# A change to a kernel

A Trainium2 kernel in raw Bass for eight cores. Each change is traced through the code before it is run; then its result is given, and at the end why.

## The inputs

From the reference program:

~~~python
D_MODEL = 1024
BATCH = 4
SEQ = 8192
DEPTH = 1
D_FF = 2816
D_CONV = D_MODEL // 2
D_POOL = D_MODEL - D_CONV
CONV_WIDTH = 31
POOL_WINDOWS = (2, 4, 8, 16)
N_POOL_GROUPS = len(POOL_WINDOWS)
POOL_GROUP = D_POOL // N_POOL_GROUPS
D_IN = 2 * D_CONV + D_POOL
RMS_EPS = 1e-6
LN_EPS = 1e-5
FFN_RES_WEIGHT = 0.5
def setup_inputs(seed: int = 0) -> dict:
    key = jax.random.key(seed)
    ks = jax.random.split(key, 24)
    f32 = jnp.float32
    def nrm(k, shape, fan_in):
        return jax.random.normal(k, shape, f32) * (fan_in ** -0.5)
    def gain(k, n):
        return 1.0 + 0.02 * jax.random.normal(k, (n,), f32)
    def bias(k, n):
        return 0.02 * jax.random.normal(k, (n,), f32)
    return {
        "x": jax.random.normal(ks[0], (BATCH, SEQ, D_MODEL), f32),
        "ffn1_norm": gain(ks[1], D_MODEL),
        "ffn1_w_gate": nrm(ks[2], (D_MODEL, D_FF), D_MODEL),
        "ffn1_w_up": nrm(ks[3], (D_MODEL, D_FF), D_MODEL),
        "ffn1_w_down": nrm(ks[4], (D_FF, D_MODEL), D_FF),
        "mix_norm": gain(ks[5], D_MODEL),
        "w_in": nrm(ks[6], (D_MODEL, D_IN), D_MODEL),
        "conv_dw": nrm(ks[7], (CONV_WIDTH, D_CONV), CONV_WIDTH),
        "conv_dw_b": bias(ks[8], D_CONV),
        "conv_ln_g": gain(ks[9], D_CONV),
        "conv_ln_b": bias(ks[10], D_CONV),
        "conv_pw": nrm(ks[11], (D_CONV, D_CONV), D_CONV),
        "pool_w": nrm(ks[12], (N_POOL_GROUPS, POOL_GROUP, POOL_GROUP), POOL_GROUP),
        "pool_scale": gain(ks[13], D_POOL),
        "w_out": nrm(ks[14], (D_CONV + D_POOL, D_MODEL), D_CONV + D_POOL),
        "ffn2_norm": gain(ks[15], D_MODEL),
        "ffn2_w_gate": nrm(ks[16], (D_MODEL, D_FF), D_MODEL),
        "ffn2_w_up": nrm(ks[17], (D_MODEL, D_FF), D_MODEL),
        "ffn2_w_down": nrm(ks[18], (D_FF, D_MODEL), D_FF),
        "final_norm": gain(ks[19], D_MODEL),
    }
~~~

## The kernel

This version passes the check below. Parts that the changes do not touch are left out, as marked.

~~~python
import numpy as np
import concourse.bass as bass
import concourse.mybir as mybir
from concourse.bass_utils import run_bass_kernel_spmd
F32 = mybir.dt.float32
BF16 = mybir.dt.bfloat16
AF = mybir.ActivationFunctionType
ALU = mybir.AluOpType
D_MODEL = 1024
D_FF = 2816
D_CONV = 512
CONV_W = 31
KC = 8
FCH = 11
CC = 4
HALO = 32
SUBW = 512
TT = 1024
NSLOT = 6
NBANK = 8
NTMP = 3
NSQ = 3
NX = 3
NFIRST = 4
RMS_EPS = 1e-6
LN_EPS = 1e-5
PH = 4
TP = SUBW // PH
HT = HALO // PH
GR = 16
LAG = 9
CG = LAG * 128
V_FFN1, V_MIX, V_FFN2, V_FIN = 0, 8, 16, 24
V_NORM = (V_FFN1, V_MIX, V_FFN2, V_FIN)
V_CB, V_LNG, V_LNB, V_PSC = 32, 48, 64, 80
NV = 84
A, B, H = 0, 1, 2
SUB_N = (SUBW, SUBW, HALO)
GROUPS = ((0, 4), (4, 4), (8, 3))
class Once:
    def __init__(self, eng):
        self.eng, self.got = eng, {}
    def wait_ge(self, s, v):
        if self.got.get(s.name, 0) < v:
            self.got[s.name] = v
            self.eng.wait_ge(s, v)
def schedule(nt):
    out = []
    def sq(j, n, s, c0, c1):
        for c in range(c0, c1):
            out.append(("sq", j, n, s, c))
    def ffn(j, f, subs, hooks):
        if f == 0 and j == 0:
            blocks = GROUPS
        else:
            blocks = ((0, 8), (8, 3))
        def up(s, fc):
            out.append(("up", j, f, s, fc))
            behind(("up", s, fc))
        def behind(key):
            for st in hooks.get(key, ()):
                if st[0] == "sq":
                    sq(*st[1:])
                else:
                    out.append(st)
        for c0, nf in blocks:
            for s in subs:
                for fc in range(c0, c0 + nf):
                    up(s, fc)
        for dg in range(2):
            for s in subs:
                for dl in range(4):
                    out.append(("down", j, f, s, 0, dg * 4 + dl))
        for g0, nf in GROUPS:
            for s in subs:
                for fi in range(nf):
                    up(s, FCH + g0 + fi)
        for s in subs:
            for dc in range(KC):
                out.append(("down", j, f, s, 1, dc))
                if dc > 0:
                    sq(j, 1 if f == 0 else 3, s, dc - 1, dc)
                behind(("down", s, dc))
            sq(j, 1 if f == 0 else 3, s, KC - 1, KC)
    for j in range(nt):
        subs = (A, B, H) if j == 0 else (A, B)
        hooks = {("down", B, 0): [("norm", j, 1, A)], ("down", B, 1): [("h", j, 1, A)]}
        if j == 0:
            for s in subs:
                out.append(("load", 0, s))
            sq(0, 0, A, 0, KC)
            out.append(("norm", 0, 0, A))
            out.append(("h", 0, 0, A))
            hooks[("up", A, 3)] = [("sq", 0, 0, B, 0, KC), ("norm", 0, 0, B), ("h", 0, 0, B)]
            hooks[("up", B, 0)] = [("sq", 0, 0, H, 0, KC)]
            hooks[("up", B, 2)] = [("norm", 0, 0, H)]
            hooks[("up", B, 3)] = [("h", 0, 0, H)]
            hooks[("down", H, 0)] = [("norm", 0, 1, B)]
            hooks[("down", H, 1)] = [("h", 0, 1, B)]
        else:
            hooks[("up", A, 0)] = [("norm", j - 1, 3, B)]
            hooks[("up", A, 1)] = [("out", j - 1, B)]
            hooks[("up", A, 4)] = [("sq", j, 0, B, 0, 4)]
            hooks[("up", A, 5)] = [("sq", j, 0, B, 4, KC)]
            hooks[("up", A, 6)] = [("norm", j, 0, B), ("h", j, 0, B)]
        ffn(j, 0, subs, hooks)
        def ag(s, c):
            out.append(("ag", j, s, c))
        def p(s, c):
            out.append(("p", j, s, c))
        last = H if j == 0 else B
        ag(A, 0)
        ag(A, 1)
        out.append(("rl", j, A, 0))
        out.append(("norm", j, 1, last))
        ag(A, 2)
        out.append(("h", j, 1, last))
        ag(A, 3)
        out.append(("rl", j, A, 1))
        for c in range(CC):
            p(A, c)
        if j == 0:
            for c in range(CC):
                ag(H, c)
            out.append(("rl", j, H, 0))
            for c in range(CC):
# ... lines 127 to 157 left out
        out.append(("yr", j, A, 3))
        out.append(("tree", j, B))
        if j == 0:
            for half in range(2):
# ... lines 162 to 165 left out
        out.append(("conv", j, B, 1))
        out.append(("evac", j, B, 0))
        out.append(("evac", j, B, 1))
        for dc in range(4):
            out.append(("wq", j, A, dc))
        for dc in range(KC):
            out.append(("wo", j, A, dc))
            if dc in (1, 2):
                out.append(("st", j, B, dc - 1))
            if dc > 0:
                sq(j, 2, A, dc - 1, dc)
        sq(j, 2, A, KC - 1, KC)
        out.append(("conv", j, B, 2))
        out.append(("conv", j, B, 3))
        out.append(("norm", j, 2, A))
        out.append(("evac", j, B, 2))
        out.append(("evac", j, B, 3))
        out.append(("h", j, 2, A))
        wo_b = [("wq", j, B, dc) for dc in range(4)]
        for dc in range(KC):
            wo_b.append(("wo", j, B, dc))
            if dc > 0:
                wo_b.append(("sq", j, 2, B, dc - 1, dc))
        wo_b.append(("sq", j, 2, B, KC - 1, KC))
        if j + 1 < nt:
            wo_b.append(("load", j + 1, A))
        hooks = {("up", A, 1): [("st", j, B, 2), ("st", j, B, 3), ("lna", j, B)],
                 ("up", A, 2): [("lnq", j, B, 0), ("yw", j, B, 0)],
                 ("up", A, 3): [("lnq", j, B, 1), ("yw", j, B, 1), ("yr", j, B, 0)],
                 ("up", A, 4): [("lnq", j, B, 2), ("yw", j, B, 2), ("yr", j, B, 1), ("lnq", j, B, 3), ("yw", j, B, 3),
                                ("yr", j, B, 2), ("yr", j, B, 3)],
                 ("up", A, 5): wo_b,
                 ("up", A, 6): [("norm", j, 2, B), ("h", j, 2, B)],
                 ("down", B, 0): [("norm", j, 3, A)], ("down", B, 1): [("out", j, A)]}
        if j + 1 < nt:
            for c in range(KC):
                hooks[("up", A if c < 4 else B, FCH + c % 4)] = [("sq", j + 1, 0, A, c, c + 1)]
            hooks[("up", A, FCH + 5)] = [("norm", j + 1, 0, A)]
            hooks[("up", A, 2 * FCH - 1)] = [("h", j + 1, 0, A)]
            hooks[("down", B, 1)].append(("load", j + 1, B))
        ffn(j, 1, (A, B), hooks)
    out.append(("norm", nt - 1, 3, B))
    out.append(("out", nt - 1, B))
    return out
def bank_table(steps):
    tab = {}
    turns = [0] * NBANK
    held = set()
    at = 0
    def give(lab, hold=False):
        nonlocal at
        while at in held:
            at = (at + 1) % NBANK
        tab[lab] = (at, turns[at])
        turns[at] += 1
        if hold:
            held.add(at)
        at = (at + 1) % NBANK
    for st in steps:
        kind = st[0]
        if kind == "up":
            give(("gate",) + st[1:])
            give(("upm",) + st[1:])
        elif kind == "ag":
            give(("a",) + st[1:])
            give(("g",) + st[1:])
        elif kind == "conv":
            give(st, hold=True)
        elif kind == "evac":
            held.discard(tab[("conv",) + st[1:]][0])
        elif kind == "st" and st[3] == 0:
            give(st[:3], hold=True)
        elif kind == "lna":
            held.discard(tab[("st",) + st[1:]][0])
        elif kind == "wq":
            give(("wo",) + st[1:], hold=True)
        elif kind == "wo":
            if st in tab:
                held.discard(tab[st][0])
            else:
                give(st)
        elif kind in ("norm", "down", "p", "fold"):
            give(st)
    return tab
def weight_order(nt):
    out = []
    for j in range(nt):
        for f in (0, 1):
            last = H if j == 0 and f == 0 else B
            nm = ("ffn1", "ffn2")[f]
            for half in range(2):
# ... lines 257 to 280 left out
def build_program(nt=4):
    TOK = nt * TT
    nc = bass.Bass("TRN2", target_bir_lowering=False)
    def din(name, shape):
        return nc.dram_tensor(name, list(shape), F32, kind="ExternalInput").ap()
# ... lines 286 to 290 left out
    W = {}
# ... lines 292 to 299 left out
    outT_d = nc.dram_tensor("outT", [D_MODEL, TOK], F32, kind="ExternalOutput").ap()
    wkeep_d = {}
    for key, name, _, nk, _, ncols, _ in weight_order(1):
        if name is not None and key[0] not in ("pw", "wr"):
            wkeep_d[key[:1] + key[2:]] = nc.dram_tensor("keep_" + "_".join(str(i) for i in key[:1] + key[2:]),
                                                        [128, nk * ncols], BF16, kind="Internal").ap()
    u_d = [nc.dram_tensor(f"u_move{s}", [CC, 128, HALO if s == H else SUBW], BF16, kind="Internal").ap() for s in range(3)]
    y_d = [nc.dram_tensor(f"y_move{s}", [CC, 128, CC * TP], BF16, kind="Internal").ap() for s in range(2)]
    wfold_d = nc.dram_tensor("wfold", [2, 128, 8 * 512], BF16, kind="Internal").ap()
# ... lines 309 to 317 left out
    tmpf = [sb(f"tmpf{i}", [128, SUBW], F32) for i in range(NTMP)]
# ... lines 319 to 323 left out
    bones = sb("bones_sb", [128, 128], BF16)
# ... lines 325 to 329 left out
    bank = [nc.alloc_psum_tensor(f"bank{i}", [128, SUBW], F32) for i in range(NBANK)]
    act = [actT[:, s * FCH * SUBW:(s + 1) * FCH * SUBW].rearrange("p (k c) -> p k c", k=FCH) for s in range(2)]
    PW = 4 + 2 * TP
# ... lines 333 to 344 left out
    def spare(j):
        flat = xbuf[(2 * j + 2) % NX][:].rearrange("p k c -> p (k c)").bitcast(BF16)
        n = CC * SUBW
        v = [flat[:, i * n:(i + 1) * n].rearrange("p (k c) -> p k c", k=CC) for i in range(4)]
        return v[0:2], [i.rearrange("p f (k t) -> p f k t", k=CC) for i in v[2:4]]
    def mixed_of(j, s):
        return spare(j)[0][s]
    def y_of(j, s):
        return spare(j)[1][s]
# ... lines 354 to 363 left out
    bank_full = [sem(f"bank_full{i}") for i in range(NBANK)]
# ... lines 365 to 371 left out
    const_ready = sem("const_ready")
# ... lines 373 to 382 left out
    csq_done = sem("csq_done")
    st_used = sem("st_used")
# ... lines 385 to 389 left out
    tree = sem("tree")
    mixed_done = sem("mixed_done")
    hist_done = sem("hist_done")
    w_kept = [sem(f"w_kept{i}") for i in range(NSLOT)]
    wf_out = [sem(f"wf_out{i}") for i in range(2)]
    steps = schedule(nt)
    BANK = bank_table(steps)
    worder = weight_order(nt)
    WN = {w[0]: n for n, w in enumerate(worder)}
    W_COUNT = []
# ... lines 400 to 404 left out
    WQ = {st for st in steps if st[0] == "wq"}
    KEPT = {}
# ... lines 407 to 412 left out
    NORM = {st[1:]: i for i, st in enumerate(norms)}
    TMP = {}
    for st in steps:
        if st[0] in ("up", "ag", "evac"):
            TMP[st] = len(TMP)
    tmp_labels = list(TMP)
    HN = {st[1:]: i for i, st in enumerate(st for st in steps if st[0] == "h")}
    FIN = {st[1:]: i for i, st in enumerate(st for st in steps if st[0] == "out")}
    def half_no(j, s):
        return 2 * j + s
    def sq_sums(i, c):
        return 7 * i + max(c, 1)
    def full_of(lab):
        b, u = BANK[lab]
        return bank_full[b], u + 1
    def free_of(lab):
        b, u = BANK[lab]
        return bank_free[b], u + 1
    def tmp_free(k):
        lab = tmp_labels[k - NTMP]
        if lab[0] == "up":
            return free_of(("upm",) + lab[1:])
        if lab[0] == "ag":
            return free_of(("a",) + lab[1:])
        _, j, s, c = lab
        if c < CC - 1:
            return st_used, (CC - 1) * half_no(j, s) + c + 1
        return full_of(("st", j, s))
    def x_of(j, s):
        return xhalo if s == H else xbuf[(2 * j + s) % NX]
    def h_of(s):
        return hhalo if s == H else hbuf[s]
    def act_of(s):
        return acthalo if s == H else act[s]
    def x_done(j, n, s, c):
        if n == 0:
            if s == H:
                return xh_in, 16
            return x_in[(2 * j + s) % NX][c], 16 * ((2 * j + s) // NX + 1)
        if n == 1:
            return free_of(("down", j, 0, s, 1, c))
        if n == 2:
            return free_of(("wo", j, s, c))
        return free_of(("down", j, 1, s, 1, c))
    def pe_program(t):
        need = Once(t)
        def open_bank(lab):
            b, u = BANK[lab]
            if u:
                need.wait_ge(bank_free[b], u)
            return bank[b], bank_full[b]
        def weights(key, fi=NFIRST - 1):
            n = WN[key]
            if n < 2:
                need.wait_ge(w_first[n][fi], 16)
            else:
                need.wait_ge(w_full[n % NSLOT], 16 * W_COUNT[n])
            return wring[n % NSLOT]
        need.wait_ge(const_ready, 1)
        for st in steps:
            kind, j = st[0], st[1]
            if kind == "norm":
                n, i = SUB_N[st[3]], NORM[st[1:]]
                ps, full = open_bank(st)
                need.wait_ge(nsq_added, sq_sums(i, KC - 1))
                t.matmul(ps[:, 0:n], lhsT=ones[:], rhs=sqb[:, 0:n], start=True, stop=True).then_inc(full, 1)
            elif kind == "up":
                _, _, f, s, fc = st
                n = SUB_N[s]
                half, r = divmod(fc, FCH)
                g, fi = divmod(r, 4)
                if f == 1 and fc < 2:
                    if fc == 0:
                        wg, wu = weights(("g", j, f, 0, 0)), weights(("u", j, f, 0, 0))
                        out = [(nm, i) for i in range(2) for nm in ("gate", "upm")]
                        opened = [open_bank((nm, j, f, s, i)) for nm, i in out]
                        for k in range(KC):
                            need.wait_ge(h_done, KC * HN[(j, 2, s)] + k + 1)
                            for (nm, i), (ps, full) in zip(out, opened):
                                w = wg if nm == "gate" else wu
                                ins = t.matmul(ps[:, 0:n], lhsT=w[:, k, i * 128:(i + 1) * 128], rhs=h_of(s)[:, k, :],
                                               start=(k == 0), stop=(k == KC - 1))
                                if k == KC - 1:
                                    ins.then_inc(full, 1)
                    continue
                for nm, key in (("gate", "g"), ("upm", "u")):
                    w = weights((key, j, f, half, g), fi)
                    ps, full = open_bank((nm,) + st[1:])
                    for k in range(KC):
                        need.wait_ge(h_done, KC * HN[(j, 2 * f, s)] + k + 1)
                        ins = t.matmul(ps[:, 0:n], lhsT=w[:, k, fi * 128:(fi + 1) * 128], rhs=h_of(s)[:, k, :],
                                       start=(k == 0), stop=(k == KC - 1))
                    ins.then_inc(full, 1)
            elif kind == "down":
                _, _, f, s, half, dc = st
                n = SUB_N[s]
                dg, dl = divmod(dc, 4)
                w0 = weights(("d", j, f, half, dg, 0))
                w1 = weights(("d", j, f, half, dg, 1))
                ps, full = open_bank(st)
                need.wait_ge(*free_of(("upm", j, f, s, half * FCH + FCH - 1)))
                for fl in range(FCH):
                    w = w0 if fl < 8 else w1
                    ins = t.matmul(ps[:, 0:n], lhsT=w[:, fl % 8, dl * 128:(dl + 1) * 128], rhs=act_of(s)[:, fl, :],
                                   start=(fl == 0), stop=(fl == FCH - 1))
                ins.then_inc(full, 1)
            elif kind == "ag":
                _, _, s, c = st
                n = SUB_N[s]
                for nm, key in (("a", "wa"), ("g", "wg")):
                    w = weights((key, j))
                    ps, full = open_bank((nm,) + st[1:])
                    for k in range(KC):
                        need.wait_ge(h_done, KC * HN[(j, 1, s)] + k + 1)
                        ins = t.matmul(ps[:, 0:n], lhsT=w[:, k, c * 128:(c + 1) * 128], rhs=h_of(s)[:, k, :],
                                       start=(k == 0), stop=(k == KC - 1))
                    ins.then_inc(full, 1)
            elif kind == "p":
                _, _, s, c = st
# ... lines 532 to 534 left out
                for k in range(KC):
                    ins = t.matmul(ps[:, 0:n], lhsT=w[:, k, c * 128:(c + 1) * 128], rhs=h_of(s)[:, k, :],
                                   start=(k == 0), stop=(k == KC - 1))
                ins.then_inc(full, 1)
            elif kind == "fold":
                _, _, half, k8 = st
# ... lines 541 to 547 left out
                else:
                    need.wait_ge(const_ready, 9)
                    ins = t.matmul(ps[:], lhsT=pls[:, k8 - CC, :], rhs=wr[:, k8, :], start=True, stop=True)
                ins.then_inc(full, 1)
            elif kind == "conv":
                _, _, s, c = st
                ps, full = open_bank(st)
                need.wait_ge(cw_done, CC * c + CC)
                need.wait_ge(g_in[s][c // 2], 64 * (j + 1))
                if j > 0:
                    need.wait_ge(hist_done, 5 * j)
                else:
                    need.wait_ge(g_in[H][0], 64)
                for q in range(CC):
                    g = CC * c + q
                    for d in range(LAG):
                        g0 = HT + s * TP - d
                        ins = t.matmul(ps[:, q * TP:(q + 1) * TP], lhsT=cw[:, g, d * 128:(d + 1) * 128],
                                       rhs=gbuf[:, g, g0:g0 + TP], start=(d == 0), stop=(d == LAG - 1))
                ins.then_inc(full, 1)
            elif kind == "st":
                _, _, s, c = st
                if c == 0:
                    need.wait_ge(const_ready, 5)
                    open_bank(("st", j, s))
                ps = bank[BANK[("st", j, s)][0]]
                full = bank_full[BANK[("st", j, s)][0]]
                k = TMP[("evac", j, s, c)]
                both = tmpf[k % NTMP][:].bitcast(BF16)
                need.wait_ge(csq_done, CC * half_no(j, s) + c + 1)
                for q in range(CC):
                    ins = t.matmul(ps[:, 0:2 * TP], lhsT=bones[:], rhs=both[:, q * 2 * TP:(q + 1) * 2 * TP],
                                   start=(c == 0 and q == 0), stop=(c == CC - 1 and q == CC - 1))
                if c < CC - 1:
                    ins.then_inc(st_used, 1)
                else:
                    ins.then_inc(full, 1)
            elif kind in ("wq", "wo"):
                _, _, s, dc = st
                lab = ("wo",) + st[1:]
                if j == 0:
                    for k in range(2 * CC):
                        need.wait_ge(*free_of(("fold", 0, dc // 4, k)))
                    w = wring[WN[("wo", 0, dc // 4)] % NSLOT]
                else:
                    w = weights(("wo", j, dc // 4))
                cols = slice(dc % 4 * 128, dc % 4 * 128 + 128)
                if kind == "wq" or ("wq",) + st[1:] not in WQ:
                    ps, full = open_bank(lab)
                    need.wait_ge(mixed_done, CC * half_no(j, s) + CC)
                    for g in range(CC):
                        t.matmul(ps[:], lhsT=w[:, CC + g, cols], rhs=mixed_of(j, s)[:, g, :], start=(g == 0), stop=False)
                if kind == "wo":
                    ps, full = bank[BANK[lab][0]], bank_full[BANK[lab][0]]
                    need.wait_ge(y_in[s], 64 * (j + 1))
                    for k in range(CC):
                        ins = t.matmul(ps[:], lhsT=w[:, k, cols], rhs=y_of(j, s)[:, :, k, :], start=False, stop=(k == CC - 1))
                    ins.then_inc(full, 1)
    def act_program(a):
        need = Once(a)
        need.wait_ge(const_ready, 3)
        need.wait_ge(c_vecs, 16)
        for st in steps:
# ... lines 611 to 636 left out
            elif kind == "up":
# ... lines 638 to 641 left out
                if k >= NTMP:
                    need.wait_ge(*tmp_free(k))
                a.activation(out=tmpf[k % NTMP][:, 0:n], in_=bank[b][:, 0:n], func=AF.Silu).then_inc(bank_free[b], 1)
            elif kind == "ag":
                n, k = SUB_N[st[2]], TMP[st]
# ... lines 647 to 649 left out
                need.wait_ge(*tmp_free(k))
                a.activation(out=tmpf[k % NTMP][:, 0:n], in_=bank[b][:, 0:n], func=AF.Tanh,
                             scale=0.5).then_inc(bank_free[b], 1)
            elif kind == "p":
                _, _, s, c = st
                b = BANK[st][0]
                need.wait_ge(*full_of(st))
                if s == H:
                    a.activation(out=pbuf[:, PH * c:PH * c + PH, 0:4],
                                 in_=bank[b][:, 0:HALO].rearrange("p (s t) -> p s t", s=PH)[:, :, 4:8],
                                 func=AF.Identity).then_inc(bank_free[b], 1)
                else:
                    c0 = 4 + s * TP
                    a.activation(out=pbuf[:, PH * c:PH * c + PH, c0:c0 + TP],
                                 in_=bank[b][:].rearrange("p (s t) -> p s t", s=PH),
                                 func=AF.Identity).then_inc(bank_free[b], 1)
            elif kind == "fold" and st[3] < CC:
                _, _, half, k8 = st
                b = BANK[st][0]
                n = WN[("wo", 0, half)]
                need.wait_ge(*full_of(worder[n - NSLOT][6]))
                need.wait_ge(*full_of(st))
                a.activation(out=wring[n % NSLOT][:, k8, :], in_=bank[b][:], func=AF.Copy).then_inc(bank_free[b], 1)
            elif kind == "evac":
                _, _, s, c = st
                lab = ("conv",) + st[1:]
                k = TMP[st]
                need.wait_ge(*free_of(lab))
                need.wait_ge(*tmp_free(k))
                both = tmpf[k % NTMP][:].bitcast(BF16).rearrange("p (q two t) -> p q two t", q=CC, two=2)
                src = convo[s][:, CC * c:CC * c + CC, :]
                a.activation(out=both[:, :, 0, :], in_=src, func=AF.Copy)
                a.activation(out=both[:, :, 1, :], in_=src, func=AF.Square).then_inc(csq_done, 1)
            elif kind == "lna":
                s = st[2]
                e = half_no(j, s)
                a.activation(out=scrap[:], in_=epsc[:, 0:1], func=AF.Ln)
                need.wait_ge(*free_of(("st", j, s)))
                a.activation(out=lnV, in_=lnV, func=AF.Ln, bias=epsc[:, 1:2]).then_inc(lnr_done, 1)
                need.wait_ge(lnr_done, 2 * e + 1)
                a.activation(out=lnV, in_=lnV, func=AF.Exp, scale=-0.5).then_inc(lnr_done, 1)
            elif kind == "lnq":
                _, _, s, q = st
                if q == 0:
                    a.activation(out=scrap[:], in_=epsc[:, 0:1], func=AF.Silu)
                for i in range(2):
                    need.wait_ge(u_out[s][i], 32 * (j + 1))
                need.wait_ge(ln_mul, CC * half_no(j, s) + q + 1)
                for c in range(CC):
                    g = CC * c + q
                    ins = a.activation(out=ypk[s][:, q, c, :], in_=convo[s][:, g, :], func=AF.Silu,
                                       scale=vecs[:, V_LNG + g:V_LNG + g + 1], bias=vecs[:, V_LNB + g:V_LNB + g + 1])
                ins.then_inc(y_done, 1)
    def dve_program(v):
        need = Once(v)
        v.memset(ones[:], 1.0).then_inc(const_ready, 1)
        v.memset(epsc[:, 0:1], RMS_EPS).then_inc(const_ready, 1)
        v.memset(epsc[:, 1:2], LN_EPS).then_inc(const_ready, 1)
        v.memset(bones[:], 0.0).then_inc(const_ready, 1)
        need.wait_ge(const_ready, 4)
        for s in range(PH):
            ins = v.memset(bones[32 * s:32 * s + 32, 32 * s:32 * s + 32], 1.0)
        ins.then_inc(const_ready, 1)
        need.wait_ge(c_vecs, 16)
        def constants():
            need.wait_ge(c_mask, 16)
            v.tensor_scalar(out=mask, in0=mask, scalar1=0.5, scalar2=None, op0=ALU.mult).then_inc(const_ready, 1)
            need.wait_ge(c_pos, 16)
            for g in range(CC):
                ins = v.tensor_scalar(out=rcnt[:, g, :], in0=posb[:], scalar1=1.0, scalar2=float(2 ** (g + 1)),
                                      op0=ALU.add, op1=ALU.min)
            ins.then_inc(const_ready, 1)
            need.wait_ge(const_ready, 7)
            v.reciprocal(out=rcnt[:], in_=rcnt[:]).then_inc(const_ready, 1)
            need.wait_ge(c_pl, 16)
            for g in range(CC):
                ins = v.tensor_scalar(out=pls[:, g, :], in0=plf[:, g * 128:(g + 1) * 128],
                                      scalar1=vecs[:, V_PSC + g:V_PSC + g + 1], scalar2=None, op0=ALU.mult)
            ins.then_inc(const_ready, 1)
        def quadrant(s, q):
            return convo[s].rearrange("p (k q) t -> p k q t", q=CC)[:, :, q, :]
        def centre(s, q):
            z = quadrant(s, q)
            v.tensor_tensor(out=z, in0=z, in1=lnM.unsqueeze(1).to_broadcast([128, CC, TP]),
                            op=ALU.subtract).then_inc(ln_sub, 1)
        def scale(j, s, q):
            e = half_no(j, s)
            z = quadrant(s, q)
            need.wait_ge(lnr_done, 2 * e + 2)
            need.wait_ge(ln_sub, CC * e + q + 1)
            v.tensor_tensor(out=z, in0=z, in1=lnV.unsqueeze(1).to_broadcast([128, CC, TP]),
                            op=ALU.mult).then_inc(ln_mul, 1)
        for st in steps:
# ... lines 743 to 771 left out
            elif kind == "up":
# ... lines 773 to 781 left out
                elif f == 1:
# ... lines 783 to 785 left out
                    else:
                        need.wait_ge(mixed_done, CC * half_no(j, B) + g + 1)
                elif f == 0 and j > 0:
                    need.wait_ge(*full_of(("down", j - 1, 1, s, 1, KC - 1)))
# ... lines 790 to 803 left out
            elif kind == "ag":
# ... lines 805 to 808 left out
                need.wait_ge(*free_of(("g",) + st[1:]))
                if s != H and j > 0:
                    need.wait_ge(y_in[s], 64 * j)
                to = uhalo if s == H else uch[s]
                v.scalar_tensor_tensor(out=to[:, c, :], in0=tmpf[k % NTMP][:, 0:n], scalar=1.0,
                                       in1=bank[b][:, 0:n], op0=ALU.add, op1=ALU.mult).then_inc(bank_free[b], 1)
            elif kind == "evac":
                _, _, s, c = st
                lab = ("conv",) + st[1:]
                b = BANK[lab][0]
                need.wait_ge(*full_of(lab))
                bias = vecs[:, V_CB + CC * c:V_CB + CC * c + CC].unsqueeze(2).to_broadcast([128, CC, TP])
                v.tensor_tensor(out=convo[s][:, CC * c:CC * c + CC, :], in0=bank[b][:].rearrange("p (q t) -> p q t", q=CC),
                                in1=bias, op=ALU.add).then_inc(bank_free[b], 1)
            elif kind == "fold" and st[3] >= CC:
                _, _, half, k8 = st
                b = BANK[st][0]
                n = WN[("wo", 0, half)]
                need.wait_ge(*full_of(worder[n - NSLOT][6]))
                need.wait_ge(*full_of(st))
                v.tensor_copy(out=wring[n % NSLOT][:, k8, :], in_=bank[b][:]).then_inc(bank_free[b], 1)
            elif kind == "lna":
                s = st[2]
                e = half_no(j, s)
                b = BANK[("st", j, s)][0]
                need.wait_ge(*full_of(("st", j, s)))
                if e > 0:
                    need.wait_ge(ln_mul, CC * e)
                v.tensor_scalar(out=lnM, in0=bank[b][:, 0:TP], scalar1=1.0 / D_CONV, scalar2=None,
                                op0=ALU.mult).then_inc(ln_small, 1)
                need.wait_ge(ln_small, 2 * e + 1)
                v.tensor_tensor(out=lnV, in0=lnM, in1=lnM, op=ALU.mult).then_inc(ln_small, 1)
                need.wait_ge(ln_small, 2 * e + 2)
                v.scalar_tensor_tensor(out=lnV, in0=bank[b][:, TP:2 * TP], scalar=1.0 / D_CONV, in1=lnV, op0=ALU.mult,
                                       op1=ALU.subtract).then_inc(bank_free[b], 1)
                need.wait_ge(csq_done, CC * e + CC)
                centre(s, 0)
                centre(s, 1)
            elif kind == "lnq":
                _, _, s, q = st
                scale(j, s, q)
                if q + 2 < CC:
                    centre(s, q + 2)
            elif kind == "wo":
# ... lines 853 to 856 left out
                need.wait_ge(*free_of(("down", j, 0, s, 1, dc)))
                v.tensor_tensor(out=xs, in0=bank[b][:], in1=xs, op=ALU.add).then_inc(bank_free[b], 1)
            elif kind == "out":
                s = st[2]
# ... lines 861 to 867 left out
    def pool_program(p):
        need = Once(p)
        w_n = [0]
        n_tree = [0]
        def load_weights(upto):
            while w_n[0] < min(upto, len(worder)):
                n = w_n[0]
                w_n[0] += 1
                _, name, r0, nk, c0, ncols, _ = worder[n]
                if name is None:
                    continue
                if n >= NSLOT:
                    need.wait_ge(*full_of(worder[n - NSLOT][6]))
                    if worder[n - NSLOT][1] is None:
                        need.wait_ge(wf_out[worder[n - NSLOT][0][2]], 16)
                    if n - NSLOT in KEPT:
                        need.wait_ge(w_kept[n % NSLOT], 16 * KEPT[n - NSLOT])
                if name == "wfold":
                    need.wait_ge(wf_out[r0], 16)
                    src = wfold_d[r0].rearrange("p (k c) -> p k c", k=8)
                elif worder[n][0][1] > 0:
                    key = worder[n][0]
                    first = WN[key[:1] + (0,) + key[2:]]
                    need.wait_ge(w_kept[first % NSLOT], 16 * KEPT[first])
                    src = wkeep_d[key[:1] + key[2:]].rearrange("p (k c) -> p k c", k=nk)
                else:
                    src = W[name][r0:r0 + nk * 128, c0:c0 + ncols].rearrange("(k p) c -> p k c", p=128)
                p.dma_start(out=wring[n % NSLOT][:, 0:nk, 0:ncols], in_=src).then_inc(w_full[n % NSLOT], 16)
        def first_weights(piece):
            cols = slice(piece * 128, (piece + 1) * 128)
            for n, name in enumerate(("ffn1_g", "ffn1_u")):
                src = W[name][:, cols].rearrange("(k p) c -> p k c", p=128)
                p.dma_start(out=wring[n][:, :, cols], in_=src).then_inc(w_first[n][piece], 16)
        def level(out, a, b):
            need.wait_ge(tree, n_tree[0])
            p.tensor_tensor(out=out, in0=a, in1=b, op=ALU.add).then_inc(tree, 1)
            n_tree[0] += 1
        first_weights(0)
# ... lines 906 to 911 left out
        def tap_tile(g):
            p.tensor_tensor(out=cw[:, g, :].rearrange("p (e c) -> p e c", c=32),
                            in0=mask.unsqueeze(1).to_broadcast([128, LAG * PH, 32]),
                            in1=taps[:, g * LAG * PH:(g + 1) * LAG * PH].unsqueeze(2).to_broadcast([128, LAG * PH, 32]),
                            op=ALU.mult).then_inc(cw_done, 1)
        need.wait_ge(c_taps, 16)
        need.wait_ge(const_ready, 6)
        n_tap = [0]
        for st in steps:
            kind, j = st[0], st[1]
            if kind == "up" and j == 0 and st[2] == 0 and st[3] != H and st[4] >= 4 and n_tap[0] < GR:
                if st[3:] == (B, 4):
                    load_weights(8)
                if st[3:] == (A, 8):
                    load_weights(10)
                if st[3:] == (A, 11):
                    load_weights(12)
                need.wait_ge(*full_of(("upm",) + st[1:]))
                tap_tile(n_tap[0])
                n_tap[0] += 1
            elif kind == "tree":
                s = st[2]
                if s == A:
                    load_weights(WN[("wr", 0, 1)] + 1 if j == 0 else WN[("g", j, 1, 0, 0)] + 1)
                    for c in range(CC):
                        need.wait_ge(*free_of(("p", j, H if j == 0 else A, c)))
                    if j > 0:
                        p.tensor_copy(out=pbuf[:, :, 0:4], in_=phist[:]).then_inc(tree, 1)
                        n_tree[0] += 1
                        i, turn = (2 * j - 1) % NX, (2 * j - 1) // NX
                        for c in range(KC):
                            need.wait_ge(x_out[i][c], 16 * (turn + 1))
                    else:
                        need.wait_ge(const_ready, 8)
                else:
                    load_weights(WN[("g", 0, 1, 0, 0)] + 1 if j == 0 else WN[("u", j, 1, 0, 1)] + 1)
                    for c in range(CC):
                        need.wait_ge(*free_of(("p", j, B, c)))
                L = 4 + TP
                for g in range(CC):
                    x = pbuf[:, PH * g:PH * g + PH, s * TP:s * TP + L]
                    s1, s2 = psc
                    if CC * half_no(j, s) + g > 0:
                        need.wait_ge(mixed_done, CC * half_no(j, s) + g)
                    level(s1[:, 1:4, :], x[:, 1:4, :], x[:, 0:3, :])
                    level(s1[:, 0:1, 1:L], x[:, 0:1, 1:L], x[:, 3:4, 0:L - 1])
                    src = s1
                    if g >= 1:
# ... lines 960 to 969 left out
                    mean = s2 if src is s1 else s1
                    need.wait_ge(tree, n_tree[0])
                    p.tensor_scalar(out=mean[:, :, 4:L], in0=src[:, :, 4:L], scalar1=1.0 / 2 ** (g + 1), scalar2=None,
                                    op0=ALU.mult).then_inc(tree, 1)
                    n_tree[0] += 1
                    if j == 0 and s == A:
                        need.wait_ge(tree, n_tree[0])
                        p.tensor_tensor(out=mean[:, :, 4:8], in0=src[:, :, 4:8],
                                        in1=rcnt[:, g, :].rearrange("p (s t) -> p s t", s=PH), op=ALU.mult).then_inc(tree, 1)
                        n_tree[0] += 1
                    need.wait_ge(tree, n_tree[0])
                    mx = mixed_of(j, s)[:, g, :].rearrange("p (s t) -> p s t", s=PH)
                    p.tensor_tensor(out=mx, in0=mean[:, :, 4:L], in1=x[:, :, 4:L], op=ALU.subtract).then_inc(mixed_done, 1)
                    if s == B and j + 1 < nt:
                        p.tensor_copy(out=phist[:, PH * g:PH * g + PH, :],
                                      in_=pbuf[:, PH * g:PH * g + PH, 2 * TP:2 * TP + 4]).then_inc(hist_done, 1)
                    if j == 0 and s == B and g == 1:
                        load_weights(WN[("u", 0, 1, 0, 1)] + 1)
                if s == B:
                    if j + 1 < nt:
                        need.wait_ge(*full_of(("conv", j, A, CC - 1)))
                        for i in range(2):
                            need.wait_ge(g_in[B][i], 64 * (j + 1))
                        p.tensor_copy(out=gbuf[:, :, 0:HT], in_=gbuf[:, :, 2 * TP:2 * TP + HT]).then_inc(hist_done, 1)
        load_weights(len(worder))
    def sp_program(e):
        need = Once(e)
        e.dma_start(out=vecs[:], in_=vecs_d).then_inc(c_vecs, 16)
        def keep(key):
            n = WN[key]
            _, _, _, nk, _, ncols, _ = worder[n]
            if n < 2:
                for q in range(NFIRST):
                    need.wait_ge(w_first[n][q], 16)
            else:
                need.wait_ge(w_full[n % NSLOT], 16 * W_COUNT[n])
            e.dma_start(out=wkeep_d[key[:1] + key[2:]].rearrange("p (k c) -> p k c", k=nk),
                        in_=wring[n % NSLOT][:, 0:nk, 0:ncols]).then_inc(w_kept[n % NSLOT], 16)
        for st in steps:
            kind, j = st[0], st[1]
            if j == 0 and kind == "up" and st[3] == A and st[4] % FCH % 4 == 0:
                keep(("g", 0, st[2], st[4] // FCH, st[4] % FCH // 4))
                keep(("u", 0, st[2], st[4] // FCH, st[4] % FCH // 4))
            if j == 0 and kind == "down" and st[3] == A and st[5] % 4 == 0:
                keep(("d", 0, st[2], st[4], st[5] // 4, 0))
                keep(("d", 0, st[2], st[4], st[5] // 4, 1))
            if j == 0 and kind == "ag" and st[2:] == (A, 0):
                keep(("wa", 0))
                keep(("wg", 0))
            if j == 0 and kind == "p" and st[2:] == (A, 0):
                keep(("wp", 0))
            if kind == "load":
                s = st[2]
                i, turn = (2 * j + s) % NX, (2 * j + s) // NX
                if s == H:
                    e.dma_start(out=xhalo, in_=xT_d[:, 0:HALO].rearrange("(k p) c -> p k c", p=128)).then_inc(xh_in, 16)
                    e.dma_start(out=plf, in_=plT_d).then_inc(c_pl, 16)
                    continue
                if j == 0 and s == B:
                    e.dma_start(out=mask, in_=mask_d).then_inc(c_mask, 16)
                    e.dma_start(out=posb[:], in_=pos_d).then_inc(c_pos, 16)
                if j > 0 and s == A:
                    need.wait_ge(*full_of(("wo", j - 1, B, KC - 1)))
                d0 = HALO + j * TT + s * SUBW
                for c in range(KC):
                    if turn > 0:
                        need.wait_ge(x_out[i][c], 16 * turn)
                    e.dma_start(out=xbuf[i][:, c, :],
                                in_=xT_d[c * 128:(c + 1) * 128, d0:d0 + SUBW]).then_inc(x_in[i][c], 16)
                if j == 0 and s == B:
                    e.dma_start(out=taps, in_=taps_d).then_inc(c_taps, 16)
            elif kind == "rl":
# ... lines 1042 to 1063 left out
            elif kind == "yw":
                _, _, s, q = st
                if j > 0:
                    need.wait_ge(y_in[s], 64 * j)
                need.wait_ge(y_done, CC * half_no(j, s) + q + 1)
                e.dma_start(out=y_d[s][q], in_=ypk[s][:, q, :, :].rearrange("p k t -> p (k t)")).then_inc(y_out[s][q], 16)
            elif kind == "yr":
# ... lines 1071 to 1103 left out
_CACHE = {}
def _pack_vecs(ffn1_norm, mix_norm, ffn2_norm, final_norm, conv_dw_b, conv_ln_g, conv_ln_b, pool_scale):
    v = np.zeros((128, NV), np.float32)
    def put(col, a):
        a = np.asarray(a, np.float32)
        k = a.shape[0] // 128
        v[:, col:col + k] = a.reshape(k, 128).T
    def put_groups(col, a):
        a = np.asarray(a, np.float32).reshape(GR, 32).T
        v[:, col:col + GR] = np.tile(a, (PH, 1))
# ... lines 1114 to 1122 left out
def _pack_taps(conv_dw):
    w = np.asarray(conv_dw, np.float32).reshape(CONV_W, GR, 32)
    t = np.zeros((PH, 32, GR, LAG, PH), np.float32)
    for r in range(PH):
        for d in range(LAG):
            for s in range(PH):
                i = CONV_W - 1 - PH * d - s + r
                if 0 <= i < CONV_W:
                    t[r, :, :, d, s] = w[i].T
    return t.reshape(128, GR * LAG * PH)
def kernel(x, ffn1_norm, ffn1_w_gate, ffn1_w_up, ffn1_w_down, mix_norm, w_in,
# ... lines 1134 to 1139 left out
    TOK = T // per_b
# ... lines 1141 to 1146 left out
    shared = {
        "vecs": _pack_vecs(ffn1_norm, mix_norm, ffn2_norm, final_norm, conv_dw_b, conv_ln_g, conv_ln_b, pool_scale),
        "taps": _pack_taps(conv_dw),
        "mask": np.tile(np.eye(32, dtype=np.float32), (PH, 1)),
# ... lines 1151 to 1180 left out
~~~

## The check

Each version is built for the chip and then run in the instruction-level simulator with its race detector on. The run must end, and the outputs must be finite and agree with the reference within bounds. A version can fail by a data race, a semaphore race, a deadlock, NaN or inf, wrong values, a read of memory that it has not written, or a refusal by the build. The simulator fills memory that was never written with NaN and refuses most reads of bytes that still belong to an earlier tile.

## Change 1, to the kernel above

~~~diff
--- before.py
+++ after.py
@@ -100,9 +100,9 @@
         else:
             hooks[("up", A, 0)] = [("norm", j - 1, 3, B)]
             hooks[("up", A, 1)] = [("out", j - 1, B)]
-            hooks[("up", A, 4)] = [("sq", j, 0, B, 0, 4)]
-            hooks[("up", A, 5)] = [("sq", j, 0, B, 4, KC)]
-            hooks[("up", A, 6)] = [("norm", j, 0, B), ("h", j, 0, B)]
+            hooks[("up", A, 3)] = [("sq", j, 0, B, 0, 4)]
+            hooks[("up", A, 4)] = [("sq", j, 0, B, 4, KC)]
+            hooks[("up", A, 5)] = [("norm", j, 0, B), ("h", j, 0, B)]
         ffn(j, 0, subs, hooks)
         def ag(s, c):
             out.append(("ag", j, s, c))
@@ -176,11 +176,14 @@
                 sq(j, 2, A, dc - 1, dc)
         sq(j, 2, A, KC - 1, KC)
         out.append(("conv", j, B, 2))
+        out.append(("norm", j, 2, A))
         out.append(("conv", j, B, 3))
-        out.append(("norm", j, 2, A))
         out.append(("evac", j, B, 2))
+        out.append(("h", j, 2, A))
         out.append(("evac", j, B, 3))
-        out.append(("h", j, 2, A))
+        out.append(("st", j, B, 2))
+        out.append(("st", j, B, 3))
+        out.append(("lna", j, B))
         wo_b = [("wq", j, B, dc) for dc in range(4)]
         for dc in range(KC):
             wo_b.append(("wo", j, B, dc))
@@ -189,10 +192,9 @@
         wo_b.append(("sq", j, 2, B, KC - 1, KC))
         if j + 1 < nt:
             wo_b.append(("load", j + 1, A))
-        hooks = {("up", A, 1): [("st", j, B, 2), ("st", j, B, 3), ("lna", j, B)],
-                 ("up", A, 2): [("lnq", j, B, 0), ("yw", j, B, 0)],
-                 ("up", A, 3): [("lnq", j, B, 1), ("yw", j, B, 1), ("yr", j, B, 0)],
-                 ("up", A, 4): [("lnq", j, B, 2), ("yw", j, B, 2), ("yr", j, B, 1), ("lnq", j, B, 3), ("yw", j, B, 3),
+        hooks = {("up", A, 1): [("lnq", j, B, 0), ("yw", j, B, 0)],
+                 ("up", A, 2): [("lnq", j, B, 1), ("yw", j, B, 1), ("yr", j, B, 0)],
+                 ("up", A, 3): [("lnq", j, B, 2), ("yw", j, B, 2), ("yr", j, B, 1), ("lnq", j, B, 3), ("yw", j, B, 3),
                                 ("yr", j, B, 2), ("yr", j, B, 3)],
                  ("up", A, 5): wo_b,
                  ("up", A, 6): [("norm", j, 2, B), ("h", j, 2, B)],
@@ -468,6 +470,22 @@
             else:
                 need.wait_ge(w_full[n % NSLOT], 16 * W_COUNT[n])
             return wring[n % NSLOT]
+        def statistics(j, s, c):
+            if c == 0:
+                need.wait_ge(const_ready, 5)
+                open_bank(("st", j, s))
+            ps = bank[BANK[("st", j, s)][0]]
+            full = bank_full[BANK[("st", j, s)][0]]
+            k = TMP[("evac", j, s, c)]
+            both = tmpf[k % NTMP][:].bitcast(BF16)
+            need.wait_ge(csq_done, CC * half_no(j, s) + c + 1)
+            for q in range(CC):
+                ins = t.matmul(ps[:, 0:2 * TP], lhsT=bones[:], rhs=both[:, q * 2 * TP:(q + 1) * 2 * TP],
+                               start=(c == 0 and q == 0), stop=(c == CC - 1 and q == CC - 1))
+            if c < CC - 1:
+                ins.then_inc(st_used, 1)
+            else:
+                ins.then_inc(full, 1)
         need.wait_ge(const_ready, 1)
         for st in steps:
             kind, j = st[0], st[1]
@@ -494,6 +512,9 @@
                                                start=(k == 0), stop=(k == KC - 1))
                                 if k == KC - 1:
                                     ins.then_inc(full, 1)
+                        if s == A:
+                            statistics(j, B, 2)
+                            statistics(j, B, 3)
                     continue
                 for nm, key in (("gate", "g"), ("upm", "u")):
                     w = weights((key, j, f, half, g), fi)
@@ -567,21 +588,8 @@
                 ins.then_inc(full, 1)
             elif kind == "st":
                 _, _, s, c = st
-                if c == 0:
-                    need.wait_ge(const_ready, 5)
-                    open_bank(("st", j, s))
-                ps = bank[BANK[("st", j, s)][0]]
-                full = bank_full[BANK[("st", j, s)][0]]
-                k = TMP[("evac", j, s, c)]
-                both = tmpf[k % NTMP][:].bitcast(BF16)
-                need.wait_ge(csq_done, CC * half_no(j, s) + c + 1)
-                for q in range(CC):
-                    ins = t.matmul(ps[:, 0:2 * TP], lhsT=bones[:], rhs=both[:, q * 2 * TP:(q + 1) * 2 * TP],
-                                   start=(c == 0 and q == 0), stop=(c == CC - 1 and q == CC - 1))
-                if c < CC - 1:
-                    ins.then_inc(st_used, 1)
-                else:
-                    ins.then_inc(full, 1)
+                if s == A or c < 2:
+                    statistics(j, s, c)
             elif kind in ("wq", "wo"):
                 _, _, s, dc = st
                 lab = ("wo",) + st[1:]
@@ -668,6 +676,7 @@
                 b = BANK[st][0]
                 n = WN[("wo", 0, half)]
                 need.wait_ge(*full_of(worder[n - NSLOT][6]))
+                need.wait_ge(w_kept[n % NSLOT], 16 * KEPT[n - NSLOT])
                 need.wait_ge(*full_of(st))
                 a.activation(out=wring[n % NSLOT][:, k8, :], in_=bank[b][:], func=AF.Copy).then_inc(bank_free[b], 1)
             elif kind == "evac":
@@ -825,6 +834,7 @@
                 b = BANK[st][0]
                 n = WN[("wo", 0, half)]
                 need.wait_ge(*full_of(worder[n - NSLOT][6]))
+                need.wait_ge(w_kept[n % NSLOT], 16 * KEPT[n - NSLOT])
                 need.wait_ge(*full_of(st))
                 v.tensor_copy(out=wring[n % NSLOT][:, k8, :], in_=bank[b][:]).then_inc(bank_free[b], 1)
             elif kind == "lna":
@@ -932,7 +942,7 @@
             elif kind == "tree":
                 s = st[2]
                 if s == A:
-                    load_weights(WN[("wr", 0, 1)] + 1 if j == 0 else WN[("g", j, 1, 0, 0)] + 1)
+                    load_weights(WN[("wp", 0)] + 1 if j == 0 else WN[("g", j, 1, 0, 0)] + 1)
                     for c in range(CC):
                         need.wait_ge(*free_of(("p", j, H if j == 0 else A, c)))
                     if j > 0:
@@ -944,7 +954,7 @@
                     else:
                         need.wait_ge(const_ready, 8)
                 else:
-                    load_weights(WN[("g", 0, 1, 0, 0)] + 1 if j == 0 else WN[("u", j, 1, 0, 1)] + 1)
+                    load_weights(WN[("g", j, 1, 0, 0)] + 1)
                     for c in range(CC):
                         need.wait_ge(*free_of(("p", j, B, c)))
                 L = 4 + TP
@@ -983,8 +993,10 @@
                     if s == B and j + 1 < nt:
                         p.tensor_copy(out=phist[:, PH * g:PH * g + PH, :],
                                       in_=pbuf[:, PH * g:PH * g + PH, 2 * TP:2 * TP + 4]).then_inc(hist_done, 1)
-                    if j == 0 and s == B and g == 1:
-                        load_weights(WN[("u", 0, 1, 0, 1)] + 1)
+                    if j == 0 and s == A and g == 1:
+                        load_weights(WN[("wr", 0, 1)] + 1)
+                    if s == B and g == 1:
+                        load_weights(WN[("u", j, 1, 0, 1)] + 1)
                 if s == B:
                     if j + 1 < nt:
                         need.wait_ge(*full_of(("conv", j, A, CC - 1)))
@@ -1013,10 +1025,9 @@
             if j == 0 and kind == "down" and st[3] == A and st[5] % 4 == 0:
                 keep(("d", 0, st[2], st[4], st[5] // 4, 0))
                 keep(("d", 0, st[2], st[4], st[5] // 4, 1))
-            if j == 0 and kind == "ag" and st[2:] == (A, 0):
+            if j == 0 and kind == "tree" and st[2] == A:
                 keep(("wa", 0))
                 keep(("wg", 0))
-            if j == 0 and kind == "p" and st[2:] == (A, 0):
                 keep(("wp", 0))
             if kind == "load":
                 s = st[2]
~~~

### Trace

1. The hunks in order.
 - Schedule, j > 0: the `sq`, `norm`, `h` hooks for sub-tile B move one `up` earlier (keys 3, 4, 5).
 - Schedule after the A output projection: `norm` goes between `conv B 2` and `conv B 3`. `h` goes between the two `evac`s. `st B 2`, `st B 3` and `lna B` move ahead of `ffn(j, 1, ...)`. This feeds `bank_table` and `TMP`.
 - Hooks: `lnq`/`yw`/`yr` of B move one `up` earlier.
 - PE: the `st` body becomes `statistics(j, s, c)`. For B with c = 2, 3 it is issued inside `up` with f == 1, fc == 0, s == A, after that step's matmuls. The `st` step issues only `s == A or c < 2`.
 - ACT and DVE `fold`: a wait on `w_kept` is added before writing `wring`.
 - Pool: `load_weights` limits move around `tree` and the g == 1 points.
 - SP: the keeps of `wa`, `wg`, `wp` move to `tree A`.

2. The PE now issues statistics later than their place in `steps`, while `bank_table` still goes by `steps`. Question: which bank does `st B` hold, and who gets it next? Relative bank numbers follow, for any j.
 - Before the `wq` steps, `conv B 0` and `conv B 1` have been released by `("evac", j, B, 0)` and `("evac", j, B, 1)`. The A statistics are allocated and released in lines partly left out. A's normalisation must precede `("yr", j, A, 3)`, so nothing of A is taken as held here.
 - `wq A 0..3`: banks 0, 1, 2, 3, held; `at` = 4.
 - `wo A 0` and `wo A 1` find their labels in `tab`, so they release 0 and 1.
 - `if dc in (1, 2)` puts `st B 0` here: it takes bank 4 with hold; `at` = 5.
 - `wo A 2` releases bank 2, `st B 1` gives nothing, `wo A 3` releases 3.
 - `wo A 4..7`: banks 5, 6, 7, 0; `at` = 1.

3. Continuing with the new order.
 - `conv B 2`: bank 1, held. `norm j 2 A`: bank 2. `conv B 3`: bank 3, held; `at` = 4.
 - `evac B 2` and `evac B 3` release 1 and 3.
 - `st B 2` and `st B 3` give nothing, as `st[3] == 0` is false.
 - `lna B` runs `held.discard(tab[("st",) + st[1:]][0])`, so bank 4 leaves `held`.
 - The first step of `ffn(j, 1, ...)` is `("up", j, 1, A, 0)`. `give(("gate",) + st[1:])` starts with `at` = 4, and 4 is no longer in `held`. The gate gets bank 4, one turn after the statistics. `upm` 0 gets 5, gate 1 gets 6, `upm` 1 gets 7.
 The seven gives after `st B 0` fill exactly the seven other banks, so the pointer comes back to the statistics bank whatever its absolute number. In the earlier order `lna` followed `up A 1`, so bank 4 was still held and the gate skipped to bank 5.

4. What must the PE wait for at `up` f = 1, A, fc = 0? `opened = [open_bank((nm, j, f, s, i)) for nm, i in out]` comes before any matmul. `open_bank` runs `need.wait_ge(bank_free[b], u)`. With the statistics at turn u0, the gate has u = u0 + 1, so the PE waits until `bank_free[4]` counts the release of turn u0. Each turn contributes one increment, and turn u0 is released only by the DVE `lna`.

5. The DVE `lna` begins with `need.wait_ge(*full_of(("st", j, s)))`, that is `bank_full[4] >= u0 + 1`. The increment for that turn is in `statistics`: c < 3 increments `st_used`, and only c = 3 does `ins.then_inc(full, 1)`. For B, `statistics(j, B, 3)` stands after the k loop of the `up` step in which the PE is waiting. The `st` step does not issue it, since `if s == A or c < 2` is false for (B, 3).
 The cycle is: PE `open_bank(gate)` needs `bank_free[4]`; DVE `lna` needs `bank_full[4]`; that needs a PE matmul behind the PE's own wait. The PE's semaphore waits are taken in program order, and no printed code raises `bank_free[4]` otherwise for this turn. A deadlock follows.

6. Could `Once` drop the wait as already met? It skips only when an earlier wait on the same semaphore asked for at least v. Before this point the PE asked at most u0 on bank 4, when opening it for the statistics. So u0 + 1 is a new wait, and it is emitted.

7. Could a bank held by something unseen change the count? A hold acquired in the left-out lines and kept across this stretch would have to come from `conv`, `st` or `wq` of A, or `conv B 0` or `conv B 1`. B's two are released in printed lines. A's `wq` holds come later. A's `conv` and `st` banks must be finished before the A output is exchanged by `yr`. With fewer free banks the seven gives would wrap past the statistics bank while skipping it, and the pointer would land elsewhere. That case has no support in the printed lines.

8. The remaining places, briefly.
 - Temporaries: `evac B 0..3` then `up A 0, 1, 2` are consecutive in `TMP`. `up A 0` reuses the slot of `evac B 1`, released by `st_used` from a c = 1 step that stays early. `up A 1` reuses that of `evac B 2`, which needs `statistics(j, B, 2)`. With fc 0 and 1 both issued before it, this would have worked with another bank.
 - `fold` waits: `KEPT[n - NSLOT]` needs the key to exist. `KEPT` and part of `weight_order` are left out. The wait guards `wring` against the later keeps of the old contents, as their move to `tree A` requires.
 - The keeps at `tree A` precede the `fold` steps, which need the pooling weights loaded at A, g == 1. Pool reaches that point without needing a fold, so no cycle shows there.
 - Hooks for j > 0 come after the stop at j = 0.

9. Weighing: the bank collision between the released `st B` label and the first gate is met in the first tile on every schedule, because it is fixed by program order and semaphore counts. No earlier race shows in the printed changes; the unseen `KEPT` table is the only small rival. The forecast is that the PE stops at the second FFN's first gate in tile 0, with DVE and ACT stopped in `lna`: a deadlock.

Verdict before the run: it deadlocks (chance of passing: 4 in 100).

### Result

The version deadlocked.

~~~text
DeadlockException: Deadlock detected!
simulate(): machine quiescent with 5 timeline(s) still parked — deadlock:
  Core 0: ACT waits for DVE, DVE waits for PE, PE waits for ACT.
  Core 0: ACT is stuck at I-14039 (EventSemaphore, just before kernel.py:697): bank_free1 (Sem109) is 31 and must be >= 32. DVE I-16784 (TensorScalarPtr, kernel.py:852) would add 1, but comes 6 instructions after I-16778, where DVE is stuck; 129 more instructions would add to it.
  Core 0: DVE is stuck at I-16778 (EventSemaphore, just before kernel.py:847): bank_full1 (Sem101) is 31 and must be >= 32. PE I-2731 (Matmult, kernel.py:511) would add 1, but comes 40 instructions after I-2691, where PE is stuck; 129 more instructions would add to it.
  Core 0: PE is stuck at I-2691 (EventSemaphore, just after kernel.py:586): bank_free1 (Sem109) is 31 and must be >= 32. ACT I-14045 (Activation, kernel.py:652) would add 1, but comes 6 instructions after I-14039, where ACT is stuck; 129 more instructions would add to it.
  Core 0: SP is stuck at I-20655 (EventSemaphore, just before kernel.py:1080): y_done (Sem219) is 4 and must be >= 5. ACT I-14056 (Activation, kernel.py:709) would add 1, but comes 17 instructions after I-14039, where ACT is stuck; 27 more instructions would add to it.
  Core 0: PL is stuck at I-19827 (EventSemaphore, just before kernel.py:905): bank_full0 (Sem100) is 33 and must be >= 35. PE I-2780 (Matmult, kernel.py:524) would add 1, but comes 89 instructions after I-2691, where PE is stuck; 127 more instructions would add to it.
~~~

## Trying a fix

Steps 3 to 5 found this cycle. Step 3's relative bank 4 is physical bank 1: PE wants `bank_free1` 32 for the first gate, ACT wants the same count in `lna`, and DVE wants `bank_full1` 32. The hold must last past `up A 1`.

~~~diff
--- before.py
+++ after.py
@@ -238,6 +238,8 @@
         elif kind == "st" and st[3] == 0:
             give(st[:3], hold=True)
-        elif kind == "lna":
+        elif kind == "lna" and st[2] == A:
             held.discard(tab[("st",) + st[1:]][0])
+        elif kind == "lnq" and st[2:] == (B, 0):
+            held.discard(tab[("st",) + st[1:3]][0])
         elif kind == "wq":
             give(("wo",) + st[1:], hold=True)
~~~

`lnq B 0` stands behind `up A 1`, so the four banks opened at fc 0 become relative 5, 6, 7, 0, all freed by earlier `wo A` steps. The late statistics then run and `lna` proceeds; bank 4 returns only at `up A 3`. Turn counts stay consistent, and A keeps its old release. The risk is a second fault in later tiles, from the earlier hooks or moved weight loads, that the first stop hid. Chance of passing: 88 in 100.

The patched version passed the check.

The run confirms that holding the statistics bank until `lnq B 0` ends the deadlock, and no later fault showed; the patched version was not run on a chip. The patch cures the fault and adds no wait of its own: only the bank table changes, so the first two gates and ups skip the held bank. Nothing of the change is given up. The change's other hunks passed together, and none was tested alone.

## Why change 1 failed

The rule comes from the code: waits taken in program order cannot be met when one needs an increment that stands behind it on the same engine. Before the change, `lna` was hooked behind `("up", A, 1)`, after the statistics in both the step list and the PE's own order, so the hold covered the first four gives. The Trainium skill's page on debugging hangs names unsatisfiable semaphore waits as a usual cause, so a chip would be expected to hang too (not run).

The trace in hindsight. The forecast was right, by the right cause; steps 3 to 5 decided it. Their bank 4 is relative, and `y_done` waiting for 5 confirms tile 0, half B.

Step 8 is false in "the pooling weights loaded at A, g == 1": that call loads up to the `wr` entries, the fold's `rhs`. The pooling weights are the `lhsT` for `k8 >= CC`, `pls`, scaled from `plf`, which SP loads.

Steps 2 and 7 assumed that nothing in left-out lines holds another bank; the collision that the message shows bears this out. Step 8's `KEPT` doubt is settled for the simulator by the patched version, which keeps those waits.

To carry over. When an engine's emission is moved away from its place in a shared step list, recheck each table derived from that list: a PSUM bank whose release waits for the delayed matmuls must not be given again to a label that the same engine opens before them.
